# A change to a kernel

A Trainium2 kernel in raw Bass. Each change is traced through the code before it is run; then its result is given, and at the end why.

## The inputs

From the reference program:

~~~python
D_MODEL = 1024
BATCH = 1
SEQ = 512
DEPTH = 1
HEAD_DIM = 64
MOBA_HEADS = 8
MOBA_BLOCK = 256
MOBA_TOPK = 3
SWA_Q_HEADS = 8
SWA_KV_HEADS = 2
SWA_WINDOW = 128
N_REL_BUCKETS = 32
REL_MAX_DISTANCE = 2048
D_FF = 4 * D_MODEL
Q_CHUNK = 128
NORM_EPS = 1e-6
MOBA_WIDTH = MOBA_HEADS * HEAD_DIM
SWA_Q_WIDTH = SWA_Q_HEADS * HEAD_DIM
SWA_KV_WIDTH = SWA_KV_HEADS * HEAD_DIM
N_ATTN_HEADS = MOBA_HEADS + SWA_Q_HEADS
IN_WIDTH = 3 * MOBA_WIDTH + SWA_Q_WIDTH + 2 * SWA_KV_WIDTH + 2 * D_MODEL
kernel_name = "hybrid_moba_swa_gated_block"
_drawn_inputs = setup_inputs
def setup_inputs(seed: int = 0) -> dict:
    key = jax.random.key(seed)
    ks = jax.random.split(key, 20)
    f32 = jnp.float32
    nrm = lambda k, shape, s: jax.random.normal(k, shape, f32) * s
    return {
        "x": nrm(ks[0], (BATCH, SEQ, D_MODEL), 1.0),
        "rel_bias": nrm(ks[1], (N_REL_BUCKETS, N_ATTN_HEADS), 0.5),
        "g_mix": 1.0 + nrm(ks[2], (DEPTH, D_MODEL), 0.02),
        "w_in": nrm(ks[3], (DEPTH, D_MODEL, IN_WIDTH), D_MODEL ** -0.5),
        "b_gate": nrm(ks[4], (DEPTH, 2 * D_MODEL), 0.02),
        "q_norm_a": 1.0 + nrm(ks[5], (DEPTH, HEAD_DIM), 0.02),
        "k_norm_a": 1.0 + nrm(ks[6], (DEPTH, HEAD_DIM), 0.02),
        "q_norm_b": 1.0 + nrm(ks[7], (DEPTH, HEAD_DIM), 0.02),
        "k_norm_b": 1.0 + nrm(ks[8], (DEPTH, HEAD_DIM), 0.02),
        "sinks": nrm(ks[9], (DEPTH, SWA_Q_HEADS), 0.5),
        "w_branch_a": nrm(ks[10], (DEPTH, MOBA_WIDTH, D_MODEL), MOBA_WIDTH ** -0.5),
        "w_branch_b": nrm(ks[11], (DEPTH, SWA_Q_WIDTH, D_MODEL), SWA_Q_WIDTH ** -0.5),
        "w_out": nrm(ks[12], (DEPTH, D_MODEL, D_MODEL), D_MODEL ** -0.5),
        "g_ffn": 1.0 + nrm(ks[13], (DEPTH, D_MODEL), 0.02),
        "w_ff1": nrm(ks[14], (DEPTH, D_MODEL, D_FF), D_MODEL ** -0.5),
        "w_ff2": nrm(ks[15], (DEPTH, D_FF, D_MODEL), D_FF ** -0.5),
    }
def setup_inputs(seed=0):
    import zlib
    import numpy as np
    out = dict(_drawn_inputs(seed))
    spreads = {}
    factors = {'g_mix': 8.0,
     'b_gate': 8.0,
     'q_norm_a': 8.0,
     'k_norm_a': 8.0,
     'q_norm_b': 8.0,
     'k_norm_b': 8.0,
     'sinks': 29.841,
     'g_ffn': 8.669}
    for name, (base, spread) in spreads.items():
        noise = np.random.default_rng([zlib.crc32(name.encode()), seed]).standard_normal(out[name].shape)
        drawn = base * np.exp(spread * noise) if base else spread * noise
        out[name] = __import__('jax').numpy.asarray(drawn.astype(out[name].dtype))
    for name, factor in factors.items():
        out[name] = (out[name] * factor).astype(out[name].dtype)
    return out
~~~

## The kernel

This version passes the check below. Parts that the changes do not touch are left out, as marked.

~~~python
import numpy as np
import concourse.bass as bass
from concourse import mybir
from contextlib import ExitStack
D, S, HD, DFF = 1024, 512, 64, 4096
P = 128
KT = D // P
QT = S // P
NBUCKET, MAXDIST, WINDOW = 32, 2048, 128
EPS = 1e-6
MASK = -1e30
NH = 16
KV_B, V_B = 0, 5
N_QKV, N_GATE, N_BRANCH, N_OUT = 18, 16, 8, 8
G_GATE = N_QKV
G_BRANCH = G_GATE + N_GATE
G_OUT = G_BRANCH + N_BRANCH
G_FF = G_OUT + N_OUT
CHUNKS = 4
PER_CHUNK = 16
N_SLABS = G_FF + CHUNKS * PER_CHUNK
RAW, WS = 4, 2
FIRST = 2
N_REST = KT // FIRST - 1
WARM_UP = 10
QKV_KIND = ["k", "q", "q", "q", "q", "v"] + ["k", "q"] * 4 + ["v"] * 4
QKV_TILE = [0, 1, 2, 3, 4, 0] + [5, 9, 6, 10, 7, 11, 8, 12] + [1, 2, 3, 4]
Y_B, Y_A = 1, 9
C_MIX, C_FFN, C_BGATE, C_NORM, C_SINK, N_PAR = 0, 8, 16, 32, 36, 44
T_A, T_B, N_TAB = 0, 640, 1024
P_BASE = [0, 128, 384, 768]
def norm_column(slab):
    return C_NORM + (0 if slab < V_B else 2) + (QKV_KIND[slab] == "q")
def build(nc, x_t, slabs, params, table, onehot, tab_dram, out):
    F32, R = mybir.dt.float32, mybir.dt.float32r
    ALU, ACT = mybir.AluOpType, mybir.ActivationFunctionType
    ctx = ExitStack()
    with ctx:
        def sb(name, shape, dt):
            return ctx.enter_context(nc.sbuf_tensor(name, shape, dt))
        def sem(name):
            return ctx.enter_context(nc.semaphore(name))
# ... lines 43 to 45 left out
        qk_hi, qk_lo = sb("qk_hi", [P, 13, S], R), sb("qk_lo", [P, 13, S], R)
        v_hi, v_lo = sb("v_hi", [P, 5, QT, 3, HD], R), sb("v_lo", [P, 5, QT, 3, HD], R)
        store = sb("store", [P, 16, S], F32)
# ... lines 49 to 51 left out
        r_all = sb("r_all", [P, S], F32)
# ... lines 53 to 55 left out
        par = sb("par", [P, N_PAR], F32)
# ... lines 57 to 61 left out
        bank = [ctx.enter_context(nc.psum_tensor(f"bank{i}", [P, 512], F32)) for i in range(8)]
# ... lines 63 to 72 left out
        tmp_a, tmp_b = probs[:, 0:S], probs[:, S:2 * S]
# ... lines 74 to 79 left out
        out_stored = sem("out_stored")
        const_ready, ident_ready = sem("const_ready"), sem("ident_ready")
        par_ready = sem("par_ready")
        w_hi_ready, w_lo_ready = sem("w_hi_ready"), sem("w_lo_ready")
        slab_done = sem("slab_done")
        acc_read = sem("acc_read")
# ... lines 86 to 96 left out
        qk_hi_ready, qk_lo_ready = sem("qk_hi_ready"), sem("qk_lo_ready")
        vt_done, v_hi_ready, v_lo_ready = sem("vt_done"), sem("v_hi_ready"), sem("v_lo_ready")
        scores_done, max_ready, neg_ready = sem("scores_done"), sem("max_ready"), sem("neg_ready")
        exp_ready, sink_ready = sem("exp_ready"), sem("sink_ready")
        den_ready, rec_ready, probs_ready = sem("den_ready"), sem("rec_ready"), sem("probs_ready")
        pt_done, pt_hi_ready, pt_lo_ready = sem("pt_done"), sem("pt_hi_ready"), sem("pt_lo_ready")
        pv_done, y_hi_ready, y_lo_ready = sem("pv_done"), sem("y_hi_ready"), sem("y_lo_ready")
        gate_ready = sem("gate_ready")
        part_ready, m_ready = sem("part_ready"), sem("m_ready")
        m_hi_ready, m_lo_ready = sem("m_hi_ready"), sem("m_lo_ready")
        x2_arrived = [sem(f"x2_arrived{i}") for i in range(KT)]
        x1_hi_ready, x1_lo_ready = sem("x1_hi_ready"), sem("x1_lo_ready")
        x1sq_ready, x1sum_ready = sem("x1sq_ready"), sem("x1sum_ready")
        ms2_done, ms2_ready, r2_ready = sem("ms2_done"), sem("ms2_ready"), sem("r2_ready")
        relu_ready, u_hi_ready, u_lo_ready = sem("relu_ready"), sem("u_hi_ready"), sem("u_lo_ready")
        sum_ready, scaled_ready, out_ready = sem("sum_ready"), sem("scaled_ready"), sem("out_ready")
        def qk_count(slab):
            return sum(kind != "v" for kind in QKV_KIND[:slab])
        def v_count(slab):
            return sum(kind == "v" for kind in QKV_KIND[:slab])
        def read(g):
            return g - N_QKV + 1
        def acc(g):
            return bank[{3: 5, 4: 6}.get(g, g % 3)]
        N_QK, N_V = qk_count(N_QKV), v_count(N_QKV)
        def key_tiles(i, qt):
            return QT - 1 - qt, min(2, qt + 1) if i < 8 else qt + 1
        def order(i, qt):
            return QT * i + (QT - 1 - qt)
        HALVES = [(3, 2), (1, 0)]
        block = ctx.enter_context(nc.Block())
        @block.sync
        def _(sp):
            def load_slab(g):
                if g >= RAW:
                    if g < RAW + 2:
                        sp.wait_ge(first_ready, g - RAW + 1)
                    if g > RAW:
                        sp.wait_ge(w_lo_ready, g - RAW)
                    else:
                        sp.wait_ge(rest_ready, N_REST)
                sp.dma_start(w_raw[:, g % RAW, :], slabs[g]).then_inc(arrived[g % RAW], 16)
            def load_first(g):
                sp.dma_start(w_raw[:, g, 0:FIRST * P], slabs[g][:, 0:FIRST * P]).then_inc(first_arrived[g], 16)
            def load_rest(g):
                sp.dma_start(w_raw[:, g, FIRST * P:D], slabs[g][:, FIRST * P:D]).then_inc(arrived[g], 16)
            def load_bias(i):
                if i >= 2:
                    sp.wait_ge(max_ready, QT * (i - 1))
                else:
                    sp.wait_ge(tab_stored, 16)
                at, n = (T_B, 2 * P) if i < 8 else (T_A, S)
                src = bass.AP(tensor=tab_dram.tensor, offset=i * N_TAB + at, ap=[[1, P], [1, n]])
                sp.dma_start(bias_m[:, i % 2, 0:n], src).then_inc(bias_arrived[i % 2], 16)
            sp.dma_start(par[:, :], params).then_inc(par_arrived, 16)
            for k in range(KT):
                sp.dma_start(store[:, k, :], x_t[k]).then_inc(x_arrived[k], 16)
                if k == 0:
                    load_first(0)
                if k == 1:
                    load_rest(0)
            load_first(1)
            load_rest(1)
            sp.dma_start(hot, onehot).then_inc(tab_arrived, 16)
            sp.dma_start(tabw[0:NBUCKET, :], table).then_inc(tab_arrived, 16)
            for g in range(2, G_FF):
                if g == 14:
                    sp.wait_ge(tab_copied, 2)
                    sp.dma_start(tab_dram, tab).then_inc(tab_stored, 16)
                if g == 16:
                    load_bias(0)
                    load_bias(1)
                if 2 <= g - 22 < NH:
                    load_bias(g - 22)
                if G_BRANCH + 6 <= g < G_OUT + 6:
                    n = g - G_BRANCH - 6
                    sp.wait_ge(acc_read, read(G_BRANCH + n))
                    sp.dma_start(store[:, n, :], x_t[n]).then_inc(x2_arrived[n], 16)
                load_slab(g)
            with sp.Fori(0, CHUNKS) as c:
                for k in range(PER_CHUNK):
                    g = sp.snap(c * PER_CHUNK + (G_FF + k))
                    sp.wait_ge(w_lo_ready, c * PER_CHUNK + (G_FF + k - RAW))
                    sp.dma_start(w_raw[:, (G_FF + k) % RAW, :],
                                 slabs[bass.ds(g, 1)].rearrange("a p n -> (a p) n")
                                 ).then_inc(arrived[(G_FF + k) % RAW], 16)
            for n in range(KT):
                sp.wait_ge(out_ready, n + 1)
                sp.dma_start(out[n], store[:, 8 + n, :]).then_inc(out_stored, 16)
            sp.wait_ge(out_stored, 16 * KT)
        @block.gpsimd
        def _(pool):
            pool.memset(ident[:, :], 0.0).then_inc(ident_ready, 1)
            pool.wait_ge(ident_ready, 1)
            pool.affine_select(out=ident[:, :], in_=ident[:, :], compare_op=ALU.not_equal, fill=1.0,
                               base=0, pattern=[[-1, P]], channel_multiplier=1).then_inc(ident_ready, 1)
            def split_lo(g, count):
                pool.wait_ge(w_hi_ready, count)
                pool.tensor_tensor(w_lo[:, g % WS, :], w_raw[:, g % RAW, :],
                                   w_hi[:, g % WS, :].bitcast(F32), ALU.subtract).then_inc(w_lo_ready, 1)
            for g in range(2):
                pool.wait_ge(w_hi_ready, 2 * g + 2)
                for k in range(FIRST, KT, FIRST):
                    part = slice(P * k, P * (k + FIRST))
                    pool.tensor_tensor(w_lo[:, g, part], w_raw[:, g, part], w_hi[:, g, part].bitcast(F32),
                                       ALU.subtract).then_inc(w_lo_ready if g and k + FIRST == KT else rest_ready, 1)
            with pool.Fori(0, (N_SLABS - 2) // RAW) as c:
                for k in range(RAW):
                    split_lo(2 + k, c * RAW + (2 + k + 3))
        @block.scalar
        def _(act):
            def split_hi(g, c=None):
                at = 0 if c is None else c * PER_CHUNK
                act.wait_ge(arrived[g % RAW], 16 * (g // RAW + 1) + (0 if c is None else c * (16 * PER_CHUNK // RAW)))
                if g >= WS:
                    act.wait_ge(slab_done, at + (g - WS + 1))
                act.activation(w_hi[:, g % WS, :], w_raw[:, g % RAW, :], ACT.Copy).then_inc(w_hi_ready, 1)
            def hi_part(g, part, loaded):
                act.wait_ge(loaded, 16)
                act.activation(w_hi[:, g, part], w_raw[:, g, part], ACT.Copy).then_inc(w_hi_ready, 1)
            act.preload_act_table_set("natural_log_exp_and_others")
            act.wait_ge(par_arrived, 16)
            for k in range(KT):
# ... lines 220 to 224 left out
                act.activation(x_hi[:, k, :], store[:, k, :], ACT.Copy,
                               scale=par[:, C_MIX + k:C_MIX + k + 1]).then_inc(x_hi_ready, 1)
            hi_part(1, slice(0, FIRST * P), first_arrived[1])
            hi_part(1, slice(FIRST * P, D), arrived[1])
            for k in range(KT):
                if k == 3:
                    split_hi(2)
                if k > 4:
                    act.wait_ge(xsum_ready, k - 4)
                act.activation(xsq[k % 4] if k else x_sum, store[:, k, :], ACT.Square).then_inc(xsq_ready, 1)
            def qkv_square(g):
                if QKV_KIND[g] != "v":
                    n = qk_count(g)
                    act.wait_ge(slab_done, g + 1)
                    if n:
                        act.wait_ge(sq_lo_ready, n)
                        act.wait_ge(ss_done, n)
                    act.activation(sq_hi, acc(g)[:, :], ACT.Square).then_inc(sq_ready, 1)
                    act.activation(sq, acc(g)[:, :], ACT.Square).then_inc(sq_ready, 1)
            def power(out_, square, in_, ready, count):
                act.activation(out_, in_, ACT.Ln).then_inc(ready, 1)
                act.wait_ge(ready, count - 2)
                act.activation(out_, out_, ACT.Exp, scale=-0.5).then_inc(ready, 1)
                act.wait_ge(ready, count - 1)
                act.activation(square, out_, ACT.Square).then_inc(ready, 1)
            def qkv_hi(g):
                t = QKV_TILE[g]
                if QKV_KIND[g] != "v":
                    act.wait_ge(pre_ready, qk_count(g) + 1)
                    act.activation(qk_hi[:, t, :], pre, ACT.Copy).then_inc(qk_hi_ready, 1)
                else:
                    act.wait_ge(vt_done, v_count(g) + 1)
                    if v_count(g) == 0:
                        act.wait_ge(const_ready, 4)
                    act.activation(v_hi[:, t, :, 0::2, :],
                                   bank[5][:, :].rearrange("p (t e d) -> p t e d", t=QT, e=2),
                                   ACT.Copy).then_inc(v_hi_ready, 1)
            def qkv_root(g):
                if QKV_KIND[g] != "v":
                    n = qk_count(g)
                    act.wait_ge(ss_read, n + 1)
                    if n:
                        act.wait_ge(fix_ready, 2 * n)
                    power(root, root_sq, mean_sq, root_ready, 3 * n + 3)
# ... lines 269 to 292 left out
            def exps(i, half):
                act.wait_ge(neg_ready, 2 * i + half + 1)
                for qt in HALVES[half]:
                    n = P * key_tiles(i, qt)[1]
                    s = probs[:, P_BASE[qt]:P_BASE[qt] + n]
                    act.activation(s, s, ACT.Exp, bias=neg[:, qt:qt + 1],
                                   accum_out=den[:, qt:qt + 1]).then_inc(exp_ready, 1)
                if i < 8:
                    a = HALVES[half][1]
                    act.activation(sink_e[:, a:a + 2], neg[:, a:a + 2], ACT.Exp,
                                   bias=par[:, C_SINK + i:C_SINK + i + 1]).then_inc(sink_ready, 1)
            def probs_t_hi(i, qt):
                n = order(i, qt)
                k0, nk = key_tiles(i, qt)
                act.wait_ge(pt_done, n + 1)
                act.activation(pt_hi[:, k0:k0 + nk, P * qt:P * qt + P],
                               bank[6 - n % 2][:, 0:P * nk].rearrange("p (k q) -> p k q", k=nk),
                               ACT.Copy).then_inc(pt_hi_ready, 1)
            exps(0, 0)
            qkv_hi(N_QKV - 1)
            exps(0, 1)
            for i in range(NH):
                probs_t_hi(i, 3)
                probs_t_hi(i, 2)
                split_hi(G_GATE + 2 + i)
                if i + 1 < NH:
                    exps(i + 1, 0)
                probs_t_hi(i, 1)
                probs_t_hi(i, 0)
                if i + 1 < NH:
                    exps(i + 1, 1)
                if i % 2:
                    act.wait_ge(pv_done, i + 1)
                    act.activation(qk_hi[:, (Y_B + i // 2) if i < 8 else (Y_A + i // 2 - 4), :],
                                   bank[7][:, :], ACT.Copy).then_inc(y_hi_ready, 1)
            def gate(n):
                for j in (n, 8 + n):
                    act.wait_ge(acc_read, read(G_GATE + j))
                    act.activation(store[:, j, :], store[:, j, :], ACT.Sigmoid,
                                   bias=par[:, C_BGATE + j:C_BGATE + j + 1]).then_inc(gate_ready, 1)
            gate(0)
            for n in range(N_BRANCH):
                split_hi(G_BRANCH + n + 2)
                if n + 1 < N_BRANCH:
                    gate(n + 1)
                act.wait_ge(m_ready, n + 1)
                act.activation(x_hi[:, n, :], tmp_a, ACT.Copy).then_inc(m_hi_ready, 1)
            for n in range(N_OUT):
                act.wait_ge(acc_read, read(G_OUT + n))
                act.activation(qk_hi[:, n, :], store[:, n, :], ACT.Copy,
                               scale=par[:, C_FFN + n:C_FFN + n + 1]).then_inc(x1_hi_ready, 1)
                split_hi(G_OUT + n + 2)
                if n >= 3:
                    act.wait_ge(x1sum_ready, n - 2)
                act.activation((tmp_a, tmp_b)[n % 2] if n else r_all[:, :], store[:, n, :],
                               ACT.Square).then_inc(x1sq_ready, 1)
            def up(j, c, last=False):
                g = G_FF + j
                at = c * PER_CHUNK
                act.wait_ge(slab_done, at + (g + 1))
                act.activation(tmp_a, bank[g % 2][:, :], ACT.Relu).then_inc(relu_ready, 1)
                if isinstance(c, int):
                    split_hi(g + 2 + c * PER_CHUNK)
                else:
                    split_hi(g + 2, c)
                act.wait_ge(acc_read, at + read(g))
                act.activation(x_hi[:, j, :], tmp_b, ACT.Copy).then_inc(u_hi_ready, 1)
            act.wait_ge(x1sum_ready, N_OUT - 1)
# ... lines 361 to 370 left out
        def _(dve):
# ... lines 372 to 374 left out
            for a in range(2):
                for b in range(2):
                    last = dve.memset(head_ones[HD * a:HD * (a + 1), HD * b:HD * (b + 1)].bitcast(F32),
                                      1.0 / HD if a == b else 0.0)
            last.then_inc(const_ready, 1)
            dve.memset(tabw[NBUCKET:NBUCKET + 1, :], MASK).then_inc(const_ready, 1)
            dve.wait_ge(par_arrived, 16)
            for a in (1, 3):
                col = par[:, C_NORM + a:C_NORM + a + 1]
                dve.tensor_scalar(col, col, HD ** -0.5, None, ALU.mult).then_inc(par_ready, 1)
            def split_first(g):
                part = slice(0, FIRST * P)
                dve.wait_ge(w_hi_ready, 2 * g + 1)
                dve.tensor_tensor(w_lo[:, g, part], w_raw[:, g, part], w_hi[:, g, part].bitcast(F32),
                                  ALU.subtract).then_inc(first_ready, 1)
            for k in range(KT):
                if k == 1:
                    split_first(0)
                dve.wait_ge(x_hi_ready, k + 1)
                dve.scalar_tensor_tensor(out=x_lo[:, k, :], in0=store[:, k, :],
                                         scalar=par[:, C_MIX + k:C_MIX + k + 1],
                                         in1=x_hi[:, k, :].bitcast(F32), op0=ALU.mult,
                                         op1=ALU.subtract).then_inc(x_lo_ready, 1)
            split_first(1)
            for k in range(1, KT):
# ... lines 400 to 403 left out
            def refine(out_, root_, square, x, ready, count):
                dve.scalar_tensor_tensor(out=out_, in0=square, scalar=-0.5, in1=x, op0=ALU.mult,
                                         op1=ALU.mult).then_inc(ready, 1)
                dve.wait_ge(ready, count - 1)
                dve.scalar_tensor_tensor(out=out_, in0=out_, scalar=1.5, in1=root_, op0=ALU.add,
                                         op1=ALU.mult).then_inc(ready, 1)
            def qk_split_squares(g):
                if QKV_KIND[g] != "v":
                    n = qk_count(g)
                    dve.wait_ge(sq_ready, 2 * n + 2)
                    if n:
                        dve.wait_ge(ss_done, n)
                    dve.tensor_tensor(sq_lo, sq, sq_hi.bitcast(F32), ALU.subtract).then_inc(sq_lo_ready, 1)
            def qk_mean(g):
                if QKV_KIND[g] != "v":
                    n = qk_count(g)
                    dve.wait_ge(ss_done, n + 1)
                    if n == 0:
                        dve.wait_ge(ms_done, 1)
                        dve.tensor_scalar(r_inv_sq, bank[6][:, :], EPS, None, ALU.add).then_inc(ms_ready, 1)
                        dve.wait_ge(ms_ready, 1)
                    else:
                        dve.wait_ge(fix_ready, 2 * n)
                    dve.scalar_tensor_tensor(out=mean_sq, in0=r_inv_sq, scalar=EPS, in1=bank[3 + n % 2][:, :],
                                             op0=ALU.mult, op1=ALU.add).then_inc(ss_read, 1)
            def qk_refine(g):
                if QKV_KIND[g] != "v":
                    n = qk_count(g)
                    dve.wait_ge(root_ready, 3 * n + 3)
                    if n:
                        dve.wait_ge(pre_ready, n)
                    refine(fix, root, root_sq, mean_sq, fix_ready, 2 * n + 2)
            def qk_norm(g):
                if QKV_KIND[g] != "v":
                    n = qk_count(g)
                    dve.wait_ge(fix_ready, 2 * n + 2)
                    if n:
                        dve.wait_ge(qk_lo_ready, n)
                    dve.wait_ge(par_ready, 2)
                    c = norm_column(g)
                    to = pre[:, ::-1] if QKV_KIND[g] == "k" else pre
                    dve.scalar_tensor_tensor(out=to, in0=acc(g)[:, :], scalar=par[:, c:c + 1],
                                             in1=fix, op0=ALU.mult, op1=ALU.mult).then_inc(pre_ready, 1)
            def v_scale(g):
                if QKV_KIND[g] == "v":
                    n = v_count(g)
                    dve.wait_ge(slab_done, g + 1)
                    dve.wait_ge(r_ready, 2)
                    if n:
                        dve.wait_ge(v_lo_ready, n)
                    dve.tensor_tensor(pre_v[:, ::-1], acc(g)[:, :], r_all[:, :], ALU.mult).then_inc(pre_v_ready, 1)
            def qkv_lo(g):
                t = QKV_TILE[g]
                if QKV_KIND[g] != "v":
                    dve.wait_ge(qk_hi_ready, qk_count(g) + 1)
                    dve.tensor_tensor(qk_lo[:, t, :], pre, qk_hi[:, t, :].bitcast(F32),
                                      ALU.subtract).then_inc(qk_lo_ready, 1)
                else:
                    dve.wait_ge(v_hi_ready, v_count(g) + 1)
                    dve.tensor_tensor(v_lo[:, t, :, 0::2, :],
                                      bank[5][:, :].rearrange("p (t e d) -> p t e d", t=QT, e=2),
                                      v_hi[:, t, :, 0::2, :].bitcast(F32),
                                      ALU.subtract).then_inc(v_lo_ready, 1)
            for g in range(N_QKV):
# ... lines 468 to 483 left out
                if g == 9:
                    dve.wait_ge(tab_done, 1)
                    dve.tensor_copy(tab[:, 0:S], bank[7][0:NH, :]).then_inc(tab_copied, 1)
                    dve.tensor_copy(tab[:, S:N_TAB], bank[6][0:NH, :]).then_inc(tab_copied, 1)
            def scores_max(i, half):
                for qt in HALVES[half]:
                    n = order(i, qt)
                    k0, nk = key_tiles(i, qt)
                    dve.wait_ge(scores_done, n + 1)
                    if qt == 3:
                        dve.wait_ge(bias_arrived[i % 2], 16 * (i // 2 + 1))
                    dve.tensor_tensor_reduce(
                        out=probs[:, P_BASE[qt]:P_BASE[qt] + P * nk], in0=bank[2 + (n + 1) % 3][:, 0:P * nk],
                        in1=bias_m[:, i % 2, 0:P * nk], scale=1.0, scalar=-3e38,
                        op0=ALU.add, op1=ALU.max, accum_out=top[:, qt:qt + 1]).then_inc(max_ready, 1)
                a = HALVES[half][1]
                dve.wait_ge(max_ready, QT * i + 2 * half + 2)
                if i < 8:
                    dve.tensor_scalar(neg[:, a:a + 2], top[:, a:a + 2], par[:, C_SINK + i:C_SINK + i + 1],
                                      -1.0, ALU.max, ALU.mult).then_inc(neg_ready, 1)
                else:
                    dve.tensor_scalar(neg[:, a:a + 2], top[:, a:a + 2], -1.0, None,
                                      ALU.mult).then_inc(neg_ready, 1)
            def normalise(i, half):
                a = HALVES[half][1]
                dve.wait_ge(exp_ready, QT * i + 2 * half + 2)
                if i < 8:
                    dve.wait_ge(sink_ready, 2 * i + half + 1)
                    dve.tensor_tensor(den[:, a:a + 2], den[:, a:a + 2], sink_e[:, a:a + 2],
                                      ALU.add).then_inc(den_ready, 1)
                    dve.wait_ge(den_ready, 2 * i + half + 1)
                dve.reciprocal(rec[:, a:a + 2], den[:, a:a + 2]).then_inc(rec_ready, 1)
                dve.wait_ge(rec_ready, 2 * i + half + 1)
                for qt in HALVES[half]:
                    s = probs[:, P_BASE[qt]:P_BASE[qt] + P * key_tiles(i, qt)[1]]
                    dve.tensor_scalar(s, s, rec[:, qt:qt + 1], None, ALU.mult).then_inc(probs_ready, 1)
            def probs_t_lo(i, qt):
                n = order(i, qt)
                k0, nk = key_tiles(i, qt)
                dve.wait_ge(pt_hi_ready, n + 1)
                dve.tensor_tensor(pt_lo[:, k0:k0 + nk, P * qt:P * qt + P],
                                  bank[6 - n % 2][:, 0:P * nk].rearrange("p (k q) -> p k q", k=nk),
                                  pt_hi[:, k0:k0 + nk, P * qt:P * qt + P].bitcast(F32),
                                  ALU.subtract).then_inc(pt_lo_ready, 1)
            def gate_scale(j):
                dve.wait_ge(slab_done, G_GATE + j + 1)
                dve.tensor_tensor(store[:, j, :], bank[j % 2][:, :], r_all[:, :],
                                  ALU.mult).then_inc(acc_read, 1)
            scores_max(0, 0)
            normalise(0, 0)
            qkv_lo(N_QKV - 1)
            scores_max(0, 1)
            normalise(0, 1)
            gate_scale(0)
            for i in range(NH):
                probs_t_lo(i, 3)
                probs_t_lo(i, 2)
                if i + 1 < NH:
                    scores_max(i + 1, 0)
                probs_t_lo(i, 1)
                probs_t_lo(i, 0)
                if i + 1 < NH:
                    normalise(i + 1, 0)
                    scores_max(i + 1, 1)
                    normalise(i + 1, 1)
                    gate_scale(i + 1)
                if i % 2:
                    t = (Y_B + i // 2) if i < 8 else (Y_A + i // 2 - 4)
                    dve.wait_ge(y_hi_ready, i // 2 + 1)
                    dve.tensor_tensor(qk_lo[:, t, :], bank[7][:, :], qk_hi[:, t, :].bitcast(F32),
                                      ALU.subtract).then_inc(y_lo_ready, 1)
            for n in range(N_BRANCH):
                g = G_BRANCH + n
                dve.wait_ge(slab_done, g + 1)
                dve.wait_ge(gate_ready, 2 * n + 2)
                if n:
                    dve.wait_ge(m_lo_ready, n)
                dve.tensor_tensor(tmp_a, bank[2 * (n % 2) + 1][:, :], store[:, n, :],
                                  ALU.mult).then_inc(part_ready, 1)
                dve.tensor_tensor(tmp_b, bank[2 * (n % 2)][:, :], store[:, 8 + n, :],
                                  ALU.mult).then_inc(acc_read, 1)
                dve.wait_ge(part_ready, n + 1)
                dve.wait_ge(acc_read, read(g))
                dve.tensor_tensor(tmp_a, tmp_a, tmp_b, ALU.add).then_inc(m_ready, 1)
                dve.wait_ge(m_hi_ready, n + 1)
                dve.tensor_tensor(x_lo[:, n, :], tmp_a, x_hi[:, n, :].bitcast(F32),
                                  ALU.subtract).then_inc(m_lo_ready, 1)
            for n in range(N_OUT):
                g = G_OUT + n
                dve.wait_ge(slab_done, g + 1)
                dve.wait_ge(x2_arrived[n], 16)
                dve.tensor_tensor(store[:, n, :], bank[4 + n % 2][:, :], store[:, n, :],
                                  ALU.add).then_inc(acc_read, 1)
                dve.memset(store[:, 8 + n, :], 0.0)
                dve.wait_ge(x1_hi_ready, n + 1)
                dve.scalar_tensor_tensor(out=qk_lo[:, n, :], in0=store[:, n, :],
                                         scalar=par[:, C_FFN + n:C_FFN + n + 1],
                                         in1=qk_hi[:, n, :].bitcast(F32), op0=ALU.mult,
                                         op1=ALU.subtract).then_inc(x1_lo_ready, 1)
                if n:
                    dve.wait_ge(x1sq_ready, n + 1)
                    if n > 1:
                        dve.wait_ge(x1sum_ready, n - 1)
                    dve.tensor_tensor(r_all[:, :], r_all[:, :], (tmp_a, tmp_b)[n % 2],
                                      ALU.add).then_inc(x1sum_ready, 1)
            def up(j, c):
                g = G_FF + j
                dve.wait_ge(relu_ready, c * 8 + (j + 1))
                if j:
                    dve.wait_ge(u_lo_ready, c * 8 + j)
                dve.tensor_tensor(tmp_b, tmp_a, tmp_a, ALU.mult).then_inc(acc_read, 1)
                dve.wait_ge(u_hi_ready, c * 8 + (j + 1))
                dve.tensor_tensor(x_lo[:, j, :], tmp_b, x_hi[:, j, :].bitcast(F32),
                                  ALU.subtract).then_inc(u_lo_ready, 1)
            with dve.Fori(0, CHUNKS - 1) as c:
                for j in range(8):
                    up(j, c)
                for n in range(8):
                    g = G_FF + 8 + n
                    dve.wait_ge(slab_done, c * PER_CHUNK + (g + 1))
                    dve.tensor_tensor(store[:, 8 + n, :], bank[g % 2][:, :], store[:, 8 + n, :],
                                      ALU.add).then_inc(acc_read, 1)
            dve.wait_ge(ms2_done, 1)
            dve.tensor_scalar(r_all[:, :], bank[6][:, :], EPS, None, ALU.add).then_inc(ms2_ready, 1)
            dve.wait_ge(ms2_ready, 1)
            dve.reciprocal(r_all[:, :], r_all[:, :]).then_inc(r2_ready, 1)
            for j in range(8):
                up(j, CHUNKS - 1)
            for n in range(8):
                g = N_SLABS - 8 + n
                o = store[:, 8 + n, :]
                dve.wait_ge(slab_done, g + 1)
                dve.tensor_tensor(o, bank[g % 2][:, :], o, ALU.add).then_inc(acc_read, 1)
                dve.wait_ge(acc_read, read(g))
                dve.wait_ge(r2_ready, 1)
                dve.tensor_tensor(o, o, r_all[:, :], ALU.mult).then_inc(scaled_ready, 1)
                dve.wait_ge(scaled_ready, n + 1)
                dve.tensor_tensor(o, o, store[:, n, :], ALU.add).then_inc(out_ready, 1)
        @block.tensor
        def _(pe):
            def products(out_, pairs, start, stop):
                last = None
                for a, (wh, wl, xh, xl) in enumerate(pairs):
                    first, end = start and a == 0, stop and a == len(pairs) - 1
                    pe.matmul(out_, wh, xh, start=first, stop=False)
                    pe.matmul(out_, wh, xl, start=False, stop=False)
                    last = pe.matmul(out_, wl, xh, start=False, stop=end)
                return last
            def weight(g, kt):
                c = slice(P * kt, P * kt + P)
                return w_hi[:, g % WS, c], w_lo[:, g % WS, c]
            def slab_part(g, acc, moving, kts, start=True, stop=True):
                return products(acc[:, :], [weight(g, kt) + moving(kt) for kt in kts], start, stop)
            def from_x(kt):
                return x_hi[:, kt, :], x_lo[:, kt, :]
            def from_qk(kt):
                return qk_hi[:, kt, :], qk_lo[:, kt, :]
            def head_norm_sum(g):
                n = qk_count(g)
                pe.wait_ge(sq_lo_ready, n + 1)
                if n >= 2:
                    pe.wait_ge(ss_read, n - 1)
                o = bank[3 + n % 2][:, :]
                pe.matmul(o, head_ones[:, :], sq_hi, start=True, stop=False)
                pe.matmul(o, head_ones[:, :], sq_lo, start=False, stop=True).then_inc(ss_done, 1)
            def v_transpose(g):
                pe.wait_ge(pre_v_ready, v_count(g) + 1)
                if v_count(g):
                    pe.wait_ge(v_lo_ready, v_count(g))
                for t in range(QT):
                    last = pe.transpose(bank[5][:, P * t:P * t + P], pre_v[:, P * t:P * t + P], ident[:, :])
                last.then_inc(vt_done, 1)
            def after(g):
                if QKV_KIND[g] == "v":
                    v_transpose(g)
                else:
                    head_norm_sum(g)
            def qkv_read(g):
                if QKV_KIND[g] == "v":
                    pe.wait_ge(pre_v_ready, v_count(g) + 1)
                else:
                    pe.wait_ge(pre_ready, qk_count(g) + 1)
            def mean_square(total, out_):
                return pe.matmul(out_[:, :], ones[:, :], total, start=True, stop=True)
# ... lines 668 to 672 left out
            AFTER = {2: 7, 3: 6, 4: 5, 5: 7}
            for g in range(N_QKV):
                if g > 1:
                    pe.wait_ge(w_lo_ready, g)
                if g > 4:
                    qkv_read(g - 3)
# ... lines 679 to 703 left out
            def scores(i, qt):
                n = order(i, qt)
                rows = slice(HD * (i % 2), HD * (i % 2) + HD)
                q = (1 + i // 2) if i < 8 else (Y_A + i // 2 - 4)
                k = 0 if i < 8 else 5 + i // 2 - 4
                k0, nk = key_tiles(i, qt)
                qs, ks = slice(P * qt, P * qt + P), slice(P * k0, P * (k0 + nk))
                if n >= 3:
                    pe.wait_ge(max_ready, n - 2)
                last = products(bank[2 + (n + 1) % 3][:, 0:P * nk],
                                [(qk_hi[rows, q, qs], qk_lo[rows, q, qs], qk_hi[rows, k, ks], qk_lo[rows, k, ks])],
                                True, True)
                last.then_inc(scores_done, 1)
            def probs_transpose(i, qt):
                n = order(i, qt)
                pe.wait_ge(probs_ready, n + 1)
                if n >= 2:
                    pe.wait_ge(pt_lo_ready, n - 1)
                for j in range(key_tiles(i, qt)[1]):
                    at = P_BASE[qt] + P * j
                    last = pe.transpose(bank[6 - n % 2][:, P * j:P * j + P], probs[:, at:at + P], ident[:, :])
                last.then_inc(pt_done, 1)
            def values(i):
                pe.wait_ge(pt_lo_ready, QT * (i + 1))
                if i % 2 == 0 and i:
                    pe.wait_ge(y_lo_ready, i // 2)
                v = 0 if i < 8 else 1 + i // 2 - 4
                e = i % 2
                for kt in reversed(range(QT)):
                    q0 = P * (QT - 1 - kt)
                    q1 = min(S, q0 + 2 * P) if i < 8 else S
                    vh, vl = v_hi[:, v, kt, e:e + 2, :], v_lo[:, v, kt, e:e + 2, :]
                    vh, vl = vh.rearrange("p a d -> p (a d)"), vl.rearrange("p a d -> p (a d)")
                    ph, pl = pt_hi[:, kt, q0:q1], pt_lo[:, kt, q0:q1]
                    o = bank[7][:, q0:q1]
                    for w, m in ((vh, ph), (vh, pl), (vl, ph)):
                        last = pe.matmul(o, w, m, start=(e == 0 and kt == QT - 1 and w is vh and m is ph),
                                         stop=(e == 1 and kt == 0 and w is vl), skip_group_check=True)
                last.then_inc(pv_done, 1)
            def gate_part(j, kts, stop):
                g = G_GATE + j
                if kts[0] == 0:
                    pe.wait_ge(w_lo_ready, g)
                    if j < 2:
                        qkv_read(g - 3)
                    else:
                        pe.wait_ge(acc_read, read(g - 2))
                last = slab_part(g, bank[j % 2], from_x, kts, kts[0] == 0, stop)
                if stop:
                    last.then_inc(slab_done, 1)
            pe.wait_ge(qk_lo_ready, N_QK)
            scores(0, 3)
# ... lines 756 to 761 left out
            gate_part(0, [3, 4, 5, 6, 7], True)
            for i in range(NH - 1):
                probs_transpose(i, 3)
                if i == 0:
                    pe.wait_ge(v_lo_ready, N_V)
                probs_transpose(i, 2)
                scores(i + 1, 3)
                scores(i + 1, 2)
                gate_part(i + 1, [0, 1, 2], False)
                probs_transpose(i, 1)
                probs_transpose(i, 0)
                scores(i + 1, 1)
                scores(i + 1, 0)
                gate_part(i + 1, [3, 4, 5, 6, 7], True)
                values(i)
            def branch_b(n):
                g = G_BRANCH + n
                pe.wait_ge(w_lo_ready, g)
                if n == 0:
                    pe.wait_ge(acc_read, read(G_BRANCH - 1))
                elif n == 1:
                    pe.wait_ge(max_ready, QT * NH)
                else:
                    pe.wait_ge(acc_read, read(g - 2))
                slab_part(g, bank[2 * (n % 2)], lambda kt: from_qk(Y_B + kt), [0, 1, 2, 3])
            def branch_a(n, kts):
                last = slab_part(G_BRANCH + n, bank[2 * (n % 2) + 1], lambda kt: from_qk(Y_A + kt - 4), kts,
                                 kts[0] == 4, kts[-1] == 7)
                if kts[-1] == 7:
                    last.then_inc(slab_done, 1)
            probs_transpose(NH - 1, 3)
            probs_transpose(NH - 1, 2)
            branch_b(0)
            probs_transpose(NH - 1, 1)
            probs_transpose(NH - 1, 0)
            pe.wait_ge(y_lo_ready, 7)
            branch_a(0, [4, 5, 6])
            values(NH - 1)
            branch_b(1)
            pe.wait_ge(y_lo_ready, 8)
            branch_a(0, [7])
            branch_a(1, [4, 5, 6, 7])
            for n in range(2, N_BRANCH):
                branch_b(n)
                branch_a(n, [4, 5, 6, 7])
            for n in range(N_OUT):
                g = G_OUT + n
                pe.wait_ge(w_lo_ready, g)
                if n >= 2:
                    pe.wait_ge(acc_read, read(g - 2))
                for kt in range(KT):
                    if n == 0:
                        pe.wait_ge(m_lo_ready, kt + 1)
                    last = slab_part(g, bank[4 + n % 2], from_x, [kt], kt == 0, kt == KT - 1)
                last.then_inc(slab_done, 1)
            def feed_forward(c):
                at = c * PER_CHUNK
                for j in range(8):
                    g = G_FF + j
                    pe.wait_ge(w_lo_ready, at + g)
                    pe.wait_ge(acc_read, at + read(g - 2))
                    for kt in range(KT):
                        if j == 0:
                            pe.wait_ge(x1_lo_ready, kt + 1)
                        last = slab_part(g, bank[g % 2], from_qk, [kt], kt == 0, kt == KT - 1)
                    last.then_inc(slab_done, 1)
                for n in range(8):
                    g = G_FF + 8 + n
                    pe.wait_ge(w_lo_ready, at + g)
                    pe.wait_ge(acc_read, at + read(g - 2))
                    for kt in range(KT):
                        if n == 0:
                            pe.wait_ge(u_lo_ready, c * 8 + (kt + 1))
                        last = slab_part(g, bank[g % 2], from_x, [kt], kt == 0, kt == KT - 1)
                    last.then_inc(slab_done, 1)
            with pe.Fori(0, CHUNKS - 1) as c:
                feed_forward(c)
            pe.wait_ge(x1sum_ready, N_OUT - 1)
            mean_square(r_all[:, :], bank[6]).then_inc(ms2_done, 1)
            feed_forward(CHUNKS - 1)
def rel_bucket(n):
    n = np.maximum(n, 0)
    exact = NBUCKET // 2
    nf = np.maximum(n, 1).astype(np.float32)
    large = exact + (np.log(nf / np.float32(exact)) / np.float32(np.log(MAXDIST / exact))
                     * np.float32(NBUCKET - exact)).astype(np.int32)
    return np.where(n < exact, n, np.minimum(large, NBUCKET - 1))
def distance_onehot():
    hot = np.zeros((NBUCKET + 1, N_TAB), np.float32)
    for at, n, limit in ((T_A, T_B, S), (T_B, N_TAB - T_B, WINDOW)):
        d = np.arange(n) - (P - 1)
        row = np.where((d >= 0) & (d < limit), rel_bucket(d), NBUCKET)
        hot[row, at + np.arange(n)] = 1.0
    return hot
def as_slabs(w):
    n = w.shape[1] // P
    return w.reshape(KT, P, n, P).transpose(2, 1, 0, 3).reshape(n, P, D)
def kernel(**inputs):
# ... lines 860 to 871 left out
    branch_b = a["w_branch_b"][0].reshape(8, HD, D)[order_b].reshape(wa, D)
# ... lines 873 to 877 left out
    def columns(v):
        return v.reshape(-1, P).T
    def twice(v):
        return np.tile(v.reshape(-1, 1), (2, 1))
    params = np.concatenate(
        [columns(a["g_mix"]), columns(a["g_ffn"]), columns(a["b_gate"]), twice(a["k_norm_b"]),
         twice(a["q_norm_b"]), twice(a["k_norm_a"]), twice(a["q_norm_a"]),
         np.tile(a["sinks"].reshape(1, 8)[:, order_b], (P, 1))], axis=1)
# ... lines 886 to 893 left out
    aps = [nc.dram_tensor(k, v.shape, F32, kind="ExternalInput").ap() for k, v in arrays.items()]
    tab_dram = nc.dram_tensor("tab_dram", (NH, N_TAB), F32, kind="Internal").ap()
    out = nc.dram_tensor("out", (KT, P, S), F32, kind="ExternalOutput").ap()
# ... lines 897 to 900 left out
~~~

## The check

Each version is built for the chip and then run in the instruction-level simulator with its race detector on. The run must end, and the outputs must be finite and agree with the reference within bounds. A version can fail by a data race, a semaphore race, a deadlock, NaN or inf, wrong values, a read of memory that it has not written, or a refusal by the build. The simulator fills memory that was never written with NaN and refuses most reads of bytes that still belong to an earlier tile. The race detector takes semaphore waits and drains, with what follows from them, as order. Queue order serves between TensorE's matmuls and transposes, except in the row-tile case below; on another engine it does not order a compute instruction's write after an earlier compute instruction's read, whatever the distance. It also counts as data races, when nothing orders them, two engines on one PSUM bank and 32-partition quadrant, reads included; two matmuls from different row tiles of one tiling mode into one bank and quadrant; and two Pool instructions in which different Q7 cores both read or both write the same 16 partitions, the cores being counted from each operand's start partition. A wait on an engine's compute instruction covers its earlier compute instructions. Most reads of SBUF or PSUM bytes last written under another tensor's name are refused, padding included.

## Change 1, to the kernel above

~~~diff
--- before.py
+++ after.py
@@ -109,7 +109,9 @@
         x1sq_ready, x1sum_ready = sem("x1sq_ready"), sem("x1sum_ready")
         ms2_done, ms2_ready, r2_ready = sem("ms2_done"), sem("ms2_ready"), sem("r2_ready")
         relu_ready, u_hi_ready, u_lo_ready = sem("relu_ready"), sem("u_hi_ready"), sem("u_lo_ready")
-        sum_ready, scaled_ready, out_ready = sem("sum_ready"), sem("scaled_ready"), sem("out_ready")
+        scaled_ready, rest_sum_ready = sem("scaled_ready"), sem("rest_sum_ready")
+        out_ready = sem("out_ready")
+        half_done = sem("half_done")
         def qk_count(slab):
             return sum(kind != "v" for kind in QKV_KIND[:slab])
         def v_count(slab):
@@ -124,6 +126,7 @@
         def order(i, qt):
             return QT * i + (QT - 1 - qt)
         HALVES = [(3, 2), (1, 0)]
+        HALF_TOKENS = [slice(0, S // 2), slice(S // 2, S)]
         block = ctx.enter_context(nc.Block())
         @block.sync
         def _(sp):
@@ -180,10 +183,13 @@
                     sp.dma_start(w_raw[:, (G_FF + k) % RAW, :],
                                  slabs[bass.ds(g, 1)].rearrange("a p n -> (a p) n")
                                  ).then_inc(arrived[(G_FF + k) % RAW], 16)
-            for n in range(KT):
+            for n in range(KT - 1):
                 sp.wait_ge(out_ready, n + 1)
                 sp.dma_start(out[n], store[:, 8 + n, :]).then_inc(out_stored, 16)
-            sp.wait_ge(out_stored, 16 * KT)
+            for h, part in enumerate(HALF_TOKENS):
+                sp.wait_ge(out_ready, KT + h)
+                sp.dma_start(out[KT - 1][:, part], store[:, 8 + KT - 1, part]).then_inc(out_stored, 16)
+            sp.wait_ge(out_stored, 16 * (KT + 1))
         @block.gpsimd
         def _(pool):
             pool.memset(ident[:, :], 0.0).then_inc(ident_ready, 1)
@@ -308,6 +314,11 @@
                 act.activation(pt_hi[:, k0:k0 + nk, P * qt:P * qt + P],
                                bank[6 - n % 2][:, 0:P * nk].rearrange("p (k q) -> p k q", k=nk),
                                ACT.Copy).then_inc(pt_hi_ready, 1)
+            def gate(n):
+                for j in (n, 8 + n):
+                    act.wait_ge(acc_read, read(G_GATE + j))
+                    act.activation(store[:, j, :], store[:, j, :], ACT.Sigmoid,
+                                   bias=par[:, C_BGATE + j:C_BGATE + j + 1]).then_inc(gate_ready, 1)
             exps(0, 0)
             qkv_hi(N_QKV - 1)
             exps(0, 1)
@@ -321,16 +332,13 @@
                 probs_t_hi(i, 0)
                 if i + 1 < NH:
                     exps(i + 1, 1)
+                else:
+                    act.preload_act_table(ACT.Sigmoid)
+                    gate(0)
                 if i % 2:
                     act.wait_ge(pv_done, i + 1)
                     act.activation(qk_hi[:, (Y_B + i // 2) if i < 8 else (Y_A + i // 2 - 4), :],
                                    bank[7][:, :], ACT.Copy).then_inc(y_hi_ready, 1)
-            def gate(n):
-                for j in (n, 8 + n):
-                    act.wait_ge(acc_read, read(G_GATE + j))
-                    act.activation(store[:, j, :], store[:, j, :], ACT.Sigmoid,
-                                   bias=par[:, C_BGATE + j:C_BGATE + j + 1]).then_inc(gate_ready, 1)
-            gate(0)
             for n in range(N_BRANCH):
                 split_hi(G_BRANCH + n + 2)
                 if n + 1 < N_BRANCH:
@@ -535,9 +543,16 @@
             scores_max(0, 1)
             normalise(0, 1)
             gate_scale(0)
+            def y_lo(i):
+                t = (Y_B + i // 2) if i < 8 else (Y_A + i // 2 - 4)
+                dve.wait_ge(y_hi_ready, i // 2 + 1)
+                dve.tensor_tensor(qk_lo[:, t, :], bank[7][:, :], qk_hi[:, t, :].bitcast(F32),
+                                  ALU.subtract).then_inc(y_lo_ready, 1)
             for i in range(NH):
                 probs_t_lo(i, 3)
                 probs_t_lo(i, 2)
+                if i and i % 2 == 0:
+                    y_lo(i - 1)
                 if i + 1 < NH:
                     scores_max(i + 1, 0)
                 probs_t_lo(i, 1)
@@ -547,11 +562,7 @@
                     scores_max(i + 1, 1)
                     normalise(i + 1, 1)
                     gate_scale(i + 1)
-                if i % 2:
-                    t = (Y_B + i // 2) if i < 8 else (Y_A + i // 2 - 4)
-                    dve.wait_ge(y_hi_ready, i // 2 + 1)
-                    dve.tensor_tensor(qk_lo[:, t, :], bank[7][:, :], qk_hi[:, t, :].bitcast(F32),
-                                      ALU.subtract).then_inc(y_lo_ready, 1)
+            y_lo(NH - 1)
             for n in range(N_BRANCH):
                 g = G_BRANCH + n
                 dve.wait_ge(slab_done, g + 1)
@@ -612,13 +623,22 @@
             for n in range(8):
                 g = N_SLABS - 8 + n
                 o = store[:, 8 + n, :]
-                dve.wait_ge(slab_done, g + 1)
-                dve.tensor_tensor(o, bank[g % 2][:, :], o, ALU.add).then_inc(acc_read, 1)
-                dve.wait_ge(acc_read, read(g))
                 dve.wait_ge(r2_ready, 1)
                 dve.tensor_tensor(o, o, r_all[:, :], ALU.mult).then_inc(scaled_ready, 1)
                 dve.wait_ge(scaled_ready, n + 1)
-                dve.tensor_tensor(o, o, store[:, n, :], ALU.add).then_inc(out_ready, 1)
+                dve.tensor_tensor(o, o, store[:, n, :], ALU.add).then_inc(rest_sum_ready, 1)
+                dve.wait_ge(rest_sum_ready, n + 1)
+                for h, part in enumerate(HALF_TOKENS if n == 7 else [slice(0, S)]):
+                    if n < 7 or h:
+                        dve.wait_ge(slab_done, g + 1)
+                    else:
+                        dve.wait_ge(half_done, 1)
+                    if n:
+                        dve.wait_ge(out_ready, n)
+                    dve.tensor_tensor(tmp_a[:, part], bank[g % 2][:, part], r_all[:, part],
+                                      ALU.mult).then_inc(acc_read, 1)
+                    dve.wait_ge(acc_read, read(g) + h)
+                    dve.tensor_tensor(o[:, part], tmp_a[:, part], o[:, part], ALU.add).then_inc(out_ready, 1)
         @block.tensor
         def _(pe):
             def products(out_, pairs, start, stop):
@@ -774,16 +794,17 @@
                 scores(i + 1, 0)
                 gate_part(i + 1, [3, 4, 5, 6, 7], True)
                 values(i)
-            def branch_b(n):
+            def branch_b(n, kts=(0, 1, 2, 3)):
                 g = G_BRANCH + n
-                pe.wait_ge(w_lo_ready, g)
-                if n == 0:
-                    pe.wait_ge(acc_read, read(G_BRANCH - 1))
-                elif n == 1:
-                    pe.wait_ge(max_ready, QT * NH)
-                else:
-                    pe.wait_ge(acc_read, read(g - 2))
-                slab_part(g, bank[2 * (n % 2)], lambda kt: from_qk(Y_B + kt), [0, 1, 2, 3])
+                if kts[0] == 0:
+                    pe.wait_ge(w_lo_ready, g)
+                    if n == 0:
+                        pe.wait_ge(acc_read, read(G_BRANCH - 1))
+                    elif n == 1:
+                        pe.wait_ge(max_ready, QT * NH)
+                    else:
+                        pe.wait_ge(acc_read, read(g - 2))
+                slab_part(g, bank[2 * (n % 2)], lambda kt: from_qk(Y_B + kt), kts, kts[0] == 0, kts[-1] == 3)
             def branch_a(n, kts):
                 last = slab_part(G_BRANCH + n, bank[2 * (n % 2) + 1], lambda kt: from_qk(Y_A + kt - 4), kts,
                                  kts[0] == 4, kts[-1] == 7)
@@ -797,9 +818,10 @@
             pe.wait_ge(y_lo_ready, 7)
             branch_a(0, [4, 5, 6])
             values(NH - 1)
-            branch_b(1)
+            branch_b(1, [0, 1])
             pe.wait_ge(y_lo_ready, 8)
             branch_a(0, [7])
+            branch_b(1, [2, 3])
             branch_a(1, [4, 5, 6, 7])
             for n in range(2, N_BRANCH):
                 branch_b(n)
@@ -814,7 +836,7 @@
                         pe.wait_ge(m_lo_ready, kt + 1)
                     last = slab_part(g, bank[4 + n % 2], from_x, [kt], kt == 0, kt == KT - 1)
                 last.then_inc(slab_done, 1)
-            def feed_forward(c):
+            def feed_forward(c, last_chunk=False):
                 at = c * PER_CHUNK
                 for j in range(8):
                     g = G_FF + j
@@ -829,6 +851,12 @@
                     g = G_FF + 8 + n
                     pe.wait_ge(w_lo_ready, at + g)
                     pe.wait_ge(acc_read, at + read(g - 2))
+                    if last_chunk and n == 7:
+                        for part, done in zip(HALF_TOKENS, (half_done, slab_done)):
+                            last = products(bank[g % 2][:, part], [weight(g, kt) + tuple(a[:, part] for a in from_x(kt))
+                                                                   for kt in range(KT)], True, True)
+                            last.then_inc(done, 1)
+                        break
                     for kt in range(KT):
                         if n == 0:
                             pe.wait_ge(u_lo_ready, c * 8 + (kt + 1))
@@ -838,7 +866,7 @@
                 feed_forward(c)
             pe.wait_ge(x1sum_ready, N_OUT - 1)
             mean_square(r_all[:, :], bank[6]).then_inc(ms2_done, 1)
-            feed_forward(CHUNKS - 1)
+            feed_forward(CHUNKS - 1, True)
 def rel_bucket(n):
     n = np.maximum(n, 0)
     exact = NBUCKET // 2
~~~

### Trace

1. The hunks, in order.
   - Semaphores: `sum_ready` goes; `rest_sum_ready` and `half_done` appear. `HALF_TOKENS` is two slices, 0:256 and 256:512.
   - SP tail: seven whole stores, then two half stores of `store[:, 15, part]` on `out_ready` 8 and 9; the final wait is 16*9.
   - ACT: `gate` is defined earlier. `gate(0)` and a Sigmoid preload move into i = 15, before the last `y_hi`.
   - DVE attention: `y_lo(i-1)` moves into even iteration i, and `y_lo(15)` follows the loop.
   - DVE tail: scale and x1 add come first, then the product of the bank with `r_all` into `tmp_a`, then the add. For n = 7 this is done per half.
   - PE: `branch_b(1)` is split around `branch_a(0, [7])`. In the last chunk, slab n = 7 is computed by token halves, signalling `half_done` and `slab_done`.

2. Constants. `G_GATE` = 18, `G_BRANCH` = 34, `G_OUT` = 42, `G_FF` = 50, `N_SLABS` = 114. `read(g)` = g - 17. The last slab is g = 113, which PE names as G_FF + 8 + 7 = 65 with `at` = 48.

3. Does the moved `y_lo` close a cycle? `values(2)` waits for `y_lo_ready` 1. That comes from `y_lo(1)` in DVE iteration 2, which needs `y_hi_ready` 1. ACT gives it at the end of iteration 1, on `pv_done` 2 from `values(1)`, and `values(1)` needs `pt_lo_ready` 8, which DVE iteration 1 gives. No later item is in the chain. A middle trip: `values(8)` waits for 4, from `y_lo(7)` in iteration 8, and `values(7)` stands before it on PE. The last: `y_lo_ready` 7 is `y_lo(13)` in iteration 14, and 8 is `y_lo(15)`, after `values(15)`, which PE issues before `pe.wait_ge(y_lo_ready, 8)`. No cycle.

4. Could bank 7 be overwritten before the moved `y_lo` reads it? Bank 7 is restarted by `values(i)` for even i, and `if i % 2 == 0 and i: pe.wait_ge(y_lo_ready, i // 2)` still stands in front of it. An odd `values(i)` belongs to the same pair. That closes it.

5. `gate(0)` in iteration 15 waits for `acc_read` read(18) = 1 and read(26) = 9. DVE's `gate_scale(8)` gives the ninth in its iteration 7. The Sigmoid touches `store` 0 and 8, which DVE wrote under those counts. The `y_hi` after it is a Copy, and the Trainium skill's page "ScalarE: Activation LUTs" has copy in every table set. Whether `preload_act_table` exists as a name cannot be read from the printed lines, so nothing rests on it.

6. `branch_b(1, [0, 1])` writes bank 2 with start at kt = 0 after `max_ready` 64. `branch_a(0, [7])` adds to bank 1. `branch_b(1, [2, 3])` resumes bank 2 with start False, and `kts[0]` = 2 skips the waits already made. The groups are in different banks, so no start clears the other's written bits. Slab 35 needs `w_lo_ready` 35. ACT's `split_hi(35)` is in i = 15 and needs `slab_done` 34, from the end of PE iteration 14. Slab 34 still owns the other weight slot. DVE reads bank 1 and bank 0 of slab 34 after `slab_done` 35 while PE fills banks 2 and 3. These are separate banks.

7. DVE tail, n = 0. `o*r_all` reads `store` 8, whose last chunk-2 write raised `acc_read`. PE waits for `acc_read` up to the last chunk-2 slab before the second up slab of chunk 3; its `slab_done` leads to ACT's `relu_ready`, which DVE's `up(1)` awaits. The write is therefore ordered. `scaled_ready` and `rest_sum_ready` n + 1 order the next two reads. `r_all` is ready by `r2_ready`.

8. Is `tmp_a` free? Its last reader is `up(7)`'s square, whose `acc_read` ACT waits for before `u_hi_ready`, which DVE waits for. For n = 1 to 7 the write waits for `out_ready` n, which covers the add that read `tmp_a`. For n = 7, h = 1 the half is disjoint from that of h = 0. The sum waits for `acc_read` 96 at h = 0 and 97 at h = 1; the DVE count reaches 96 after the first half product and 97 after the second. All counts fit.

9. SP. `out_ready` reaches 7 after n = 6, then 8 and 9. The half DMA on 8 reads columns 0:256 of `store` 15, while DVE's later write is to 256:512. The stores total 7 + 2 = 9, which is the 144 awaited. No race there.

10. PE's last slab. It waits for `w_lo_ready` 113 and `acc_read` read(111) = 94, so the slab two back has been read from its bank. Then `products(bank[g % 2][:, part], ...)` runs 24 matmuls for part 0:256 with g = 65, bank 1, and the last raises `half_done`. The same loop then issues 24 more matmuls into `bank[1][:, 256:512]`, with no wait between, and raises `slab_done` to 114.

11. What does DVE do meanwhile? For n = 7, h = 0 the branch `if n < 7 or h` is false, so it takes `dve.wait_ge(half_done, 1)` only. It then runs `dve.tensor_tensor(tmp_a[:, part], bank[g % 2][:, part], r_all[:, part], ALU.mult)` with g = 113, also bank 1, columns 0:256, all 128 partitions. Nothing in that read depends on `slab_done` 114.

12. Does any line order this read against PE's second half? PE has no wait after `half_done`. DVE's wait covers matmuls only up to the one that raised it. The columns are disjoint, at bytes 0 to 1023 and 1024 to 2047, yet both are in one 2 KiB bank and in all four quadrants. The Trainium skill's page "PSUM — Partial Sum Buffer" states that a TensorE write and a VectorE read on one bank and quadrant collide even at disjoint columns, with wrong data for the reader. The check counts that as a data race.

13. Is the clear by the second half's start harmful in itself? It clears written bits over bank 1, not data, and the first half is already complete. The values there would stand; only the unordered access remains.

14. Weighing. Steps 3 to 9 close on their waits. The fault of steps 10 to 12 is unordered on every schedule, and overlap is likely, because DVE can be ready on `half_done` while 24 matmuls remain. No earlier failure was found. The forecast is a PSUM bank conflict on bank 1, between DVE's first-half product and PE's second-half matmuls of the last slab.

Verdict before the run: it fails with a data race (chance of passing: 4 in 100).

### Result

The version failed with a data race.

~~~text
PsumBankConflict: PSUM bank conflict (core 0): DVE READ(bank1) and the earlier PE WRITE(bank1) both use PSUM bank 1, partitions 0-31, and nothing orders them: the earlier instruction is PE instruction #3338 and engine DVE is only synchronized with PE instructions through #3316.
Prior Instruction I-5767 :  PE Matmult out=[dt.float32@bank1_set+256:[[512, 128], [1, 256]]] in=[dt.float32r@x_hi_set+3840:[[4096, 128], [1, 256]], dt.float32r@w_hi_set+1920:[[2048, 128], [1, 128]]] start_tensor_calc=False stop_tensor_calc=False tile_size=(128, 128) tile_position=(0, 0) 
Current Instruction I-2623 : DVE TensorTensor wait:S[out_ready]>=7 out=[dt.float32@probs_set:[[1280, 128], [1, 256]]] in=[dt.float32@bank1_set:[[512, 128], [1, 256]], dt.float32@r_all_set:[[512, 128], [1, 256]]] op=AluOpType.mult  update:S[acc_read]++1
~~~

## Trying a fix

Steps 10 to 12 found this: I-2623 is DVE's product for h = 0, I-5767 (#3338) is the kt = 7 matmul at column 256, and #3316 raised `half_done`. The second half needs another bank; bank 2 is idle there and keeps the overlap.

~~~diff
--- before.py
+++ after.py
@@ -636,5 +636,5 @@
                     if n:
                         dve.wait_ge(out_ready, n)
-                    dve.tensor_tensor(tmp_a[:, part], bank[g % 2][:, part], r_all[:, part],
+                    dve.tensor_tensor(tmp_a[:, part], bank[2 if h else g % 2][:, part], r_all[:, part],
                                       ALU.mult).then_inc(acc_read, 1)
                     dve.wait_ge(acc_read, read(g) + h)
@@ -853,6 +853,6 @@
                     pe.wait_ge(acc_read, at + read(g - 2))
                     if last_chunk and n == 7:
-                        for part, done in zip(HALF_TOKENS, (half_done, slab_done)):
-                            last = products(bank[g % 2][:, part], [weight(g, kt) + tuple(a[:, part] for a in from_x(kt))
+                        for b, part, done in zip((g % 2, 2), HALF_TOKENS, (half_done, slab_done)):
+                            last = products(bank[b][:, part], [weight(g, kt) + tuple(a[:, part] for a in from_x(kt))
                                                                    for kt in range(KT)], True, True)
                             last.then_inc(done, 1)
~~~

DVE's first product reads bank 1 while PE fills bank 2; its second reads bank 2 only after `slab_done` 114. Bank 2 was last read in the branch phase, under `acc_read` counts far below the 94 that PE awaits. No count changes. What remains unseen is the code after the old failure, the half sums and stores, whose waits 96, 97, 8 and 9 fit. A pass is likely. Chance of passing: 93 in 100.

The patched version passed the check.

The run confirms that two banks close the conflict and that the later half sums, the counts 96 and 97 and the nine stores hold under the check; the patched version was not run on a chip. That bank 2 is idle in the last chunk is read from the printed lines; ACT's lines 361 to 370 are left out, and for them the argument rests on the pass. The patch cures the fault without an added wait. It keeps the early first half and its overlap, giving up only idle bank 2 for the last slab. The change's other hunks ran only together, so none is proven alone.

## Why change 1 failed

The deciding rule is one bank and quadrant, disjoint columns included; it comes from the stated check and from the Trainium skill's page "PSUM — Partial Sum Buffer". Before the change DVE read the last slab's whole bank after `slab_done` 114, which that slab's last matmul raises, and no later matmul wrote it. On trn2 an overlap would raise `PSUM_COLLISION` and mostly give the reader wrong data, by that page.

The trace in hindsight. The forecast was right, by the true cause, and steps 10 to 12 decided it. Recounting gives `read(111)` = 94, `read(113)` = 96, `acc_read` 97 for the second half, nine stores for 144, and `y_lo_ready` 4 from `y_lo(7)`. The patched version keeps the moved `y_lo`, `gate(0)` and the split `branch_b(1)`, so its pass supports steps 3 to 9 under the check and settles step 5's doubt about `preload_act_table`: the name exists.

To carry over. When one matmul slab's output is split so that a reader can start on the first part early, check that the remaining matmuls write another PSUM bank (or another quadrant), or that a wait orders them and the read, one after the other; disjoint columns of one bank do not separate TensorE's writes from VectorE's reads.
